# A change to a kernel

A Trainium2 kernel in raw Bass. Each change is traced through the code before it is run; then its result is given, and at the end why.

## The inputs

From the reference program:

~~~python
D_MODEL = 1024
BATCH = 1
SEQ = 256
DEPTH = 4
N_MIXERS = 3
HEAD_DIM = 64
ROT_DIM = HEAD_DIM // 4
ROPE_THETA = 500000.0
NORM_EPS = 1e-6
D_FF = 4 * D_MODEL
DIFF_HEADS = D_MODEL // (2 * HEAD_DIM)
DIFF_QK_WIDTH = DIFF_HEADS * 2 * HEAD_DIM
DIFF_V_DIM = 2 * HEAD_DIM
DIFF_IN = 2 * DIFF_QK_WIDTH + DIFF_HEADS * DIFF_V_DIM
DENSE_Q_BLOCK = 128
MOBA_HEADS = D_MODEL // HEAD_DIM
MOBA_BLOCK = 256
MOBA_TOPK = 3
MOBA_Q_CHUNK = 32
MOBA_IN = 3 * MOBA_HEADS * HEAD_DIM
SWA_HEADS = D_MODEL // HEAD_DIM
SWA_KV_HEADS = SWA_HEADS // 8
SWA_WINDOW = 128
SWA_Q_BLOCK = SWA_WINDOW
SWA_IN = (SWA_HEADS + 2 * SWA_KV_HEADS) * HEAD_DIM
N_DIFF = (DEPTH + 2) // 3
N_MOBA = (DEPTH + 1) // 3
N_SWA = DEPTH // 3
DEPTH_2 = 2
D_MIX = D_MODEL
CONV_WIDTH = D_MIX // 4
CONV_GROUPS = 4
CONV_K = 31
MLA_HEADS = 8
MLA_NOPE = 64
MLA_ROPE = 32
MLA_QK = MLA_NOPE + MLA_ROPE
MLA_V = 64
MLA_WIDTH = MLA_HEADS * MLA_V
Q_LORA = 768
KV_LORA = 256
ROPE_THETA_2 = 10000.0
Q_BLOCK = 128
def setup_inputs(seed=0):
    out = dict(first_inputs(seed))
    for name, value in second_inputs(seed + 1).items():
        if name != "x":
            out[name + "_2"] = value
    return out
def setup_inputs(seed=0):
    import zlib
    import numpy as np
    out = dict(_drawn_inputs(seed))
    spreads = {}
    factors = {'conv_b_2': 4.944,
     'conv_ln_g_2': 4.622,
     'conv_ln_b_2': 8.0,
     'conv_pw_b_2': 6.974,
     'q_norm_g_2': 8.0,
     'kv_norm_g_2': 3.597,
     'qk_q_g_2': 8.0,
     'qk_k_g_2': 8.0,
     'sg_ln_g_2': 8.0,
     'sg_ln_b_2': 8.0,
     'branch_norm_g_2': 2.853}
    for name, (base, spread) in spreads.items():
        noise = np.random.default_rng([zlib.crc32(name.encode()), seed]).standard_normal(out[name].shape)
        drawn = base * np.exp(spread * noise) if base else spread * noise
        out[name] = __import__('jax').numpy.asarray(drawn.astype(out[name].dtype))
    for name, factor in factors.items():
        out[name] = (out[name] * factor).astype(out[name].dtype)
    return out
~~~

## The kernel

This version passes the check below. Parts that the changes do not touch are left out, as marked.

~~~python
import math
from contextlib import ExitStack
import concourse.bass as bass
import numpy as np
from concourse import mybir
FP32 = mybir.dt.float32
FP32R = mybir.dt.float32r
INT32 = mybir.dt.int32
BF16 = mybir.dt.bfloat16
ALU = mybir.AluOpType
ACT = mybir.ActivationFunctionType
AXIS = mybir.AxisListType
P = 128
SEQ, D = 256, 1024
TT = SEQ // P
KT = D // P
FF = 4 * D
DEPTH, DEPTH_2 = 4, 2
HEAD = 64
# ... lines 20 to 23 left out
BANK = 512
SLOT = 4096
CONV_K = 31
# ... lines 27 to 33 left out
QL, KVL = 768, 256
# ... lines 35 to 46 left out
ROWS_A = [("conv_w_2", DEPTH_2 * CONV_K * 2), ("conv_b_2", DEPTH_2 * 2)]
ROWS_B = [("attn_norm_g", DEPTH * KT), ("mlp_norm_g", DEPTH * KT), ("diff_subln_g", 2), ("norm_g_2", DEPTH_2 * KT),
# ... lines 49 to 69 left out
    def one(self, k=1):
        self.n += k
        return self.sem, k
    def after(self, k=1):
        self.n += k
        return self.sem, self.n + self.turn
    def now(self, back=0):
        return self.sem, self.n - back + self.turn
class Tallies:
    def __init__(self, sems):
        self.of = {name: Tally(s) for name, s in sems.items()}
        self.loaded = [self.of[f"raw_loaded{s}"] for s in range(2)]
        self.filled = [self.of[f"filled{p}"] for p in range(10)]
        self.emptied = [self.of[f"emptied{p}"] for p in range(10)]
        self.block = 0
# ... lines 85 to 87 left out
def build(nc, a, out):
    ctx = ExitStack()
    with ctx:
        def sb(name, shape, dt=FP32):
            return ctx.enter_context(nc.sbuf_tensor(name, shape, dt))
        raw = sb("raw", [P, 2, SLOT])
        whi = sb("whi", [P, 2, SLOT], FP32R)
        wlo = sb("wlo", [P, 2, SLOT], FP32R)
        h = sb("h", [P, TT, D])
        xhi = sb("xhi", [P, KT, SEQ], FP32R)
        xlo = sb("xlo", [P, KT, SEQ], FP32R)
# ... lines 99 to 107 left out
        ident = sb("ident", [P, P])
# ... lines 109 to 116 left out
        wsg = sb("wsg", [P, DEPTH_2, 4, P])
# ... lines 118 to 146 left out
        fing = swab[:, 0:D]
# ... lines 148 to 158 left out
        lamv = qT[:, 0:2, :].rearrange("p a (b n) -> p (a b) n", b=2)
        pair = [ctx.enter_context(nc.psum_tensor(f"pair{i}", [P, 2, BANK], FP32)) for i in range(4)]
        sem_names = ["raw_loaded0", "raw_loaded1", "hi_split", "lo_split", "block_used",
                     "filled0", "filled1", "filled2", "filled3", "filled4", "filled5", "filled6", "filled7", "filled8",
# ... lines 163 to 169 stand in the diff
                     "sig_ready", "glu_ready", "channels_ready", "conv_ready", "pool_conv_ready", "shared_key_copied", "heads_squared", "ln_ready", "silu_ready", "zsilu_ready", "qk_ready", "gelu_ready",
                     "vln_ready", "branches_ready", "y_ready", "stored"]
        sems = {n: ctx.enter_context(nc.semaphore(n)) for n in sem_names}
        def tallies():
            return Tallies(sems)
# ... lines 175 to 177 left out
        def after_turns(t, per, count, blocks):
# ... lines 179 to 181 left out
            t.block += (count - 1) * blocks
        MLP_TURN = {"raw_loaded0": 32, "raw_loaded1": 32, "hi_split": 8, "lo_split": 8, "block_used": 8,
                    "emptied0": 1, "emptied1": 1, "ahi_written": 2, "alo_written": 2}
        def slot(buf, s, T, w):
# ... lines 186 to 191 stand in the diff
                plan += [KT * w for _, w in in_blocks(mixer)] + [full] * (2 + 2 * (FF // BANK))
            plan = [(cols, 1) for cols in plan]
            for _ in range(DEPTH_2):
                plan += [(T * w, 1) for _, _, T, w in BLOCKS_2] + [(full, 2), (full, 1)]
            return plan
        def gain(name, layer, n=KT):
            at = ROW_AT[name] + layer * n
            return lambda kt: colsB[:, at + kt:at + kt + 1]
        def gain_latent(layer):
            q, kv = gain("q_norm_g_2", layer, 6), gain("kv_norm_g_2", layer, 2)
            return lambda kt: q(kt) if kt < 6 else kv(kt - 6)
        def gain_branch(layer):
            g = gain("branch_norm_g_2", layer)
# ... lines 205 to 210 left out
        def lanes(ap, shape):
            return ap.to_broadcast(shape)
        def in_blocks(mixer):
            if mixer == "swa":
# ... lines 215 to 220 stand in the diff
            def take(fill, n):
                return sum([fill.pop(0) for _ in range(n)], [])
            def head_pair(h, fill, before, after, half=None, late=()):
                split = list(late) + ([] if half is None else [("split", half)])
                done = [("outputs", h // 2)] if h % 2 and (mixer != "diff" or h == 7) else []
                return ([("scores", h)] + take(fill, before) + [("turn", h)] + split + take(fill, after) + [("mix", h)] + done)
            def normed(q):
                return [("outputs", q)] if mixer == "diff" else []
            both = [("split", 0), ("split", 1)]
            ins = [eighths("in", b) for b in range(len(in_blocks(mixer)))]
            out0, out1 = eighths("out", 0), eighths("out", 1)
            steps = take(ins[0], 8) + both + take(ins[1], 8) + [("rope", 0)]
            if mixer == "swa":
                steps += [("split", 0)] + take(ins[2], 4) + [("heads", 0)] + head_pair(0, ins[2], 2, 0, 1)
# ... lines 235 to 271 left out
        HALF_PAIRS = {4: (1, 0), 5: (1, 1), 6: (2, 0), 7: (2, 1), 8: (3, 0), 9: (3, 1)}
# ... lines 273 to 287 left out
        def heads(mixer, hp, c):
            if mixer == "mla":
                return qT[0:QK2, 2 * hp + c, :], kT[0:QK2, 2 * hp + c, :]
            rows = slice(c * HEAD, (c + 1) * HEAD)
# ... lines 292 to 338 left out
        def pair_tile(p, j):
            if p in HALF_PAIRS:
                p, half = HALF_PAIRS[p]
                return pair[p][:, half, j * SEQ:(j + 1) * SEQ]
            return pair[p][:, j // 2, (j % 2) * SEQ:(j % 2 + 1) * SEQ]
        block = ctx.enter_context(nc.Block())
        emptied_by_layer = []
        @block.scalar
        def _(act):
            t = tallies()
            plan = block_plan()
            def split(some=(0, 1)):
                if not plan:
                    return
                s = t.block % 2
                cols_of, transfers = plan[0]
                if 0 in some:
                    act.wait_ge(*t.loaded[s].after(16 * transfers))
                for half in some:
                    cols = halves(cols_of)[half]
                    act.activation(whi[:, s, cols], raw[:, s, cols], ACT.Copy).then_inc(*t["hi_split"].one())
# ... lines 360 to 365 stand in the diff
                act.wait_ge(*t.filled[p].after())
                for j, kt in enumerate(kts):
                    g = scale_of(kt) if scale_of else 1.0
                    act.activation(x_hi[:, kt, :], pair_tile(p, j), ACT.Copy, scale=g).then_inc(*t["xhi_written"].one())
                t.emptied[p].n += 1
            def sum_squares(parts, at=0, junk=(flat_sm, flat_pT)):
                for n, src in enumerate(parts):
                    if n >= len(junk):
                        act.wait_ge(*t["squares_summed"].now())
                    act.activation(junk[n % len(junk)][:, 0:src.shape[-1]], src, ACT.Square, accum_out=ss[:, at + n:at + n + 1])\
                        .then_inc(*t["squares_summed"].one())
# ... lines 377 to 385 stand in the diff
                    t.emptied[3].n += 1
                for _ in range(waiting):
                    split()
                sum_squares([h[:, tt, :] for tt in range(TT)])
                if root:
                    roots(TT)
            def results(p, dst, w, scale):
                if p == 2:
                    for tt in range(TT):
                        used(1)
                        m = act.activation(dst(tt), pair[p][:, tt, 0:w], ACT.Copy, scale=scale(tt))
# ... lines 397 to 400 left out
            def queries_out(mixer, g):
                rows = QK2 if mixer == "mla" else P
                p, pk = head_pairs_of_banks(mixer, g)
                act.wait_ge(*t.filled[p].after())
                act.activation(qT[0:rows, 4 * g:4 * g + 4, :], pair[p][0:rows, :, :].rearrange("p b (j n) -> p (b j) n", j=2),
                               ACT.Copy).then_inc(*t.emptied[p].one())
# ... lines 407 to 418 left out
            def probs_out(mixer, hp):
                p = score_pair(mixer, hp)
                if mixer == "diff":
                    act.wait_ge(*t.filled[p].after())
                    act.activation(pT[:, hp % 2, 0, :], pair[p][:, 0, 0:384], ACT.Copy).then_inc(*t.emptied[p].one())
# ... lines 424 to 426 left out
            def outputs(mixer, q):
                p = outputs_at(q)
                if mixer == "diff":
                    act.wait_ge(*t.filled[p].after())
                    parts = [(tt, j) for tt in range(TT) for j in range(2)]
# ... lines 432 to 509 left out
            def second(layer):
                norm(gain("norm_g_2", layer), fresh=layer == 0, waiting=1 if layer else 0)
                act.wait_ge(*t["rstd_ready"].after())
                for step in second_steps():
# ... lines 514 to 520 left out
                    elif what == "conv_in":
                        act.wait_ge(*t.filled[0].after())
                        act.activation(ypad[:, 1, CONV_K - 1:], pair[0][:, 0, SEQ:], ACT.Copy).then_inc(*t["channels_ready"].one())
                        act.activation(ypad[:, 0, CONV_K - 1:], pair[0][:, 0, 0:SEQ], ACT.Copy).then_inc(*t.emptied[0].one())
                    elif what == "latents":
# ... lines 526 to 531 left out
                        act.activation(kfull[:, :, :].rearrange("p t (h d) -> p t h d", d=QK2)[:, :, :, NOPE:QK2],
                                       lanes(kr, [P, TT, H2, ROPE2]), ACT.Copy).then_inc(*t["shared_key_copied"].one())
# ... lines 534 to 577 left out
                    elif what == "y":
                        g = gain_branch(layer)
                        if n == 0:
                            turn_split(range(0, 2), 8, g)
                            turn_split(range(2, 4), 9, g)
                        else:
                            turn_split(range(4, 8), 0, g)
                    elif what == "out_results":
                        used()
                    elif what == "split":
                        split((n,))
                    else:
                        mix_tokens("mla", [step])
                if layer == DEPTH_2 - 1:
# ... lines 592 to 598 stand in the diff
                    act.dma_start(tile_at[ROW_AT[name]:ROW_AT[name] + n, :], flat.rearrange("(r p) -> r p", p=P))\
                        .then_inc(*t["rows_loaded"].one(16))
            act.wait_ge(*t.filled[2].after())
            act.activation(colsA[:, :], pair[2][:, 0, 0:N_ROWS_A], ACT.Copy)
# ... lines 603 to 617 stand in the diff
                norm(gain("mlp_norm_g", layer), root=False)
                mlp()
            used()
            t.emptied[2].n += 1
            t.emptied[3].n += 1
# ... lines 623 to 627 left out
            split()
            for layer in range(DEPTH_2):
                second(layer)
        @block.tensor
        def _(pe):
            t = tallies()
            def free(p):
                for q in (p,) + SHARED_WITH[p]:
                    if t.emptied[q].n:
                        pe.wait_ge(*t.emptied[q].now())
                t.emptied[p].n += 1
            def products(dst, x, w, first, last):
                (x_hi, x_lo), (w_hi, w_lo) = x, w
# ... lines 641 to 656 stand in the diff
                        open_layer(u)
                    tt, k = units[u]
                    tok = slice(tt * P, (tt + 1) * P)
                    m = products(pair[p][:, tt, 0:w], (x[0][:, k0 + k, tok], x[1][:, k0 + k, tok]),
                                 (w_hi[:, k, :], w_lo[:, k, :]), k == 0, k == T - 1)
                    if k == T - 1:
                        m.then_inc(*t["block_used"].one())
                if some[-1] == n - 1:
                    t.block += 1
            def open_layer(u):
                if u in (0, 8):
                    pe.wait_ge(*t["bank_split"].after())
                elif u in (2, 10):
                    turned(u // 8)
                elif u == 4:
                    turn_stream(1)
            def turn_stream(half, fresh=False):
                if not fresh:
                    pe.wait_ge(*t.emptied[2 + half].now())
                turn(range(4 * half, 4 * half + 4), half, h_tile)
            BY_COLUMNS = [(n, tt, f) for n in range(2) for tt in range(TT) for f in range(4)]
            BY_FEATURES = sorted(BY_COLUMNS, key=lambda u: u[2] // 2)
            def accumulate(x_hi, x_lo, first, last, order, eighth=None, closing=False, operand=None, tiles=range(4)):
# ... lines 680 to 683 left out
                for u in some:
                    n, tt, f = order[u]
                    if u == 0:
                        pe.wait_ge(*t["lo_split"].after(2))
# ... lines 688 to 694 left out
                    cols, tok = slice(n * BANK, (n + 1) * BANK), slice(tt * P, (tt + 1) * P)
# ... lines 696 to 703 left out
            def turn(kts, p, tile):
# ... lines 705 to 708 left out
                m.then_inc(*t.filled[p].one())
            def turned(*pairs):
                for p in pairs:
                    pe.wait_ge(*t.emptied[p].now())
            def turn_heads(mixer, g):
# ... lines 714 to 717 left out
                rows = QK2 if mixer == "mla" else P
                for p, tiles, tile in zip(head_pairs_of_banks(mixer, g), (range(4 * g, 4 * g + 4), turned_keys(mixer, g)),
# ... lines 720 to 726 left out
                    m.then_inc(*t.filled[p].one())
            def scores(mixer, hp):
# ... lines 729 to 742 left out
                m.then_inc(*t.filled[p].one())
            def turn_probs(mixer, hp):
# ... lines 745 to 747 left out
                free(p)
                for c in range(1 if mixer == "diff" else 2):
                    for at, _, _ in PBLOCKS:
                        m = pe.transpose(pair[p][:, c, at:at + P], sm[:, hp % 2, c, at:at + P], ident[:, :])
                m.then_inc(*t.filled[p].one())
            def mix_values(mixer, hp):
                pe.wait_ge(*t.emptied[score_pair(mixer, hp)].now())
                j, b = hp % 4, hp % 2
                if b == 0:
                    free(outputs_at(hp // 2))
# ... lines 758 to 760 left out
                for c in range(1 if mixer == "diff" else 2):
                    for qt in range(TT):
                        at = (j % 2) * SEQ + qt * P + c * V2
                        for col, _, kt in [x for x in PBLOCKS if x[1] == qt]:
                            m = pe.matmul(pair[1][:, j // 2, at:at + w], pT[:, b, c, col:col + P], values(mixer, hp, c, kt),
                                          start=kt == 0, stop=kt == qt)
                if b == 1:
                    m.then_inc(*t.filled[outputs_at(hp // 2)].one())
# ... lines 769 to 775 stand in the diff
                        scores(mixer, n)
                    elif what == "turn":
                        turn_probs(mixer, n)
                    elif what == "mix":
# ... lines 780 to 783 left out
                    elif what == "out":
                        out_part(n, lambda u: turned(features_at(mixer, 2 * n + u // 8)) if u % 8 == 0 else None, eighth[0])
            def mlp(closing):
                def up(j, opening=False):
                    pe.wait_ge(*t["lo_split"].after(2))
                    free(j % 2)
                    s = t.block % 2
                    w_hi, w_lo = slot(whi, s, KT, BANK), slot(wlo, s, KT, BANK)
                    units = [(f, k) for f in (0, 2, 1, 3) for k in range(KT)]
                    if opening:
                        units.sort(key=lambda u: (u[0] % 2, u[1] // (KT // 2) if u[0] % 2 == 0 else 0))
                    for u, (f, k) in enumerate(units):
                        if opening and u == 0:
                            t["bank_split"].n += 1
                        elif opening and u > 2:
                            open_layer(u)
                        cols = slice(f * P, (f + 1) * P)
# ... lines 801 to 819 left out
            def block_products(layer, b, eighth):
                weights, _, T, w = BLOCKS_2[b]
                if weights == "w_in_2":
                    token_major(2 + b % 2, T, w, 0, eighth, opening=b == 0)
                elif eighth in (None, 0):
                    k0 = QL // P if weights == "w_ukv_2" else 0
# ... lines 826 to 828 left out
            def second(layer):
                for step in second_steps():
# ... lines 831 to 833 left out
                    elif what == "conv_in":
# ... lines 835 to 840 left out
                        m.then_inc(*t.filled[0].one())
# ... lines 842 to 846 left out
                    elif what == "conv_norm":
# ... lines 848 to 854 left out
                        m.then_inc(*t.filled[4].one())
# ... lines 856 to 861 left out
                    elif what == "sgu_mix":
                        pe.wait_ge(*t["vln_ready"].after())
                        free(8)
                        for tt in range(TT):
                            for g in range(4):
                                m = pe.matmul(pair[3][:, 0, tt * SGW + g * 64:tt * SGW + (g + 1) * 64], wsg[:, layer, g, :],
                                              qkv[:, tt, V0 + g * 64:V0 + (g + 1) * 64], start=True, stop=True)
                        m.then_inc(*t.filled[8].one())
# ... lines 870 to 876 left out
                    elif what == "out":
                        if step[2] == 0:
                            turned(*((8, 9) if n == 0 else (0,)))
                        accumulate(xhi, xlo, n == 0, n == 1, BY_COLUMNS, step[2], n == 1 and layer < DEPTH_2 - 1,
                                   tiles=range(4 * n, 4 * n + 4))
                    else:
# ... lines 883 to 905 stand in the diff
            pe.wait_ge(sems["h_ready"], 1)
            turn_stream(0, fresh=True)
            for layer in range(DEPTH_2):
                second(layer)
                emptied_by_layer.append({p: t.emptied[p].n for p in (2, 3)})
        @block.vector
        def _(dve):
            t = tallies()
            plan = block_plan()
# ... lines 915 to 919 left out
            def split(some=(0, 1)):
                if not plan:
                    return
                s = t.block % 2
                for half in some:
                    cols = halves(plan[0][0])[half]
                    dve.wait_ge(*t["hi_split"].after())
                    dve.tensor_tensor(wlo[:, s, cols], raw[:, s, cols], whi[:, s, cols].bitcast(FP32), ALU.subtract)\
                        .then_inc(*t["lo_split"].one())
# ... lines 929 to 934 stand in the diff
                t.filled[p].n += 1
                for j, kt in enumerate(kts):
                    if j % 2 == 0:
                        dve.wait_ge(*t["xhi_written"].after(2))
                    g = scale_of(kt) if scale_of else 1.0
                    m = dve.scalar_tensor_tensor(out=x[1][:, kt, :], in0=pair_tile(p, j), scalar=g,
                                                 in1=x[0][:, kt, :].bitcast(FP32), op0=ALU.mult, op1=ALU.subtract)
                    if by_bank and j == 1:
                        m.then_inc(*t["bank_split"].one())
                m.then_inc(*t.emptied[p].one())
            def variances(widths, root=True, at=0):
                some = slice(at, at + sum(n for n, _ in widths))
                dve.wait_ge(*t["squares_summed"].after(some.stop - some.start))
                for n, w in widths:
                    m = dve.tensor_scalar(var[:, at:at + n], ss[:, at:at + n], 1.0 / w, EPS, ALU.mult, ALU.add)
                    at += n
                if root:
                    m.then_inc(*t["var_ready"].one())
                    dve.wait_ge(*t["std_ready"].after())
                    dve.reciprocal(rstd[:, some], std[:, some]).then_inc(*t["rstd_ready"].one())
                    dve.wait_ge(*t["rstd_ready"].now())
# ... lines 956 to 967 stand in the diff
            def results(p, dst, w, scale):
                if p == 3:
                    for tt in range(TT):
                        used(1)
                        m = dve.tensor_scalar(dst(tt), pair[p][:, tt, 0:w], scale(tt), None, ALU.mult)
# ... lines 973 to 976 left out
            def biased_results(n):
                c0, w = in_blocks("swa")[n]
                p = 2 + n % 2
                for tt in range(TT):
                    used(1)
                    m = dve.scalar_tensor_tensor(out=qkv[:, tt, c0:c0 + w], in0=pair[p][:, tt, 0:w], scalar=rstd[:, tt:tt + 1],
                                                 in1=swab[:, c0:c0 + w], op0=ALU.mult, op1=ALU.add)
                m.then_inc(*t.emptied[p].one())
            def rope(view, n, half, cos, sin, place):
                shape = [P, TT, n, half]
                x1, x2 = view(0, half), view(half, 2 * half)
# ... lines 988 to 994 left out
                dve.tensor_tensor(x1, tmp[0], tmp[1], ALU.subtract).then_inc(*t["dve_step"].one())
                return dve.tensor_tensor(x2, tmp[2], tmp[3], ALU.add)
            def rotate(mixer, g):
                dve.wait_ge(*t.emptied[2].now())
                dve.wait_ge(*t.emptied[3].now())
                parts = [(g * BANK, 8)]
# ... lines 1001 to 1017 left out
            def keys_out(mixer, g):
                rows = QK2 if mixer == "mla" else P
# ... lines 1020 to 1023 left out
                if keys:
                    n = len(keys)
                    dve.wait_ge(*t.filled[pk].after())
# ... lines 1027 to 1029 left out
            def shifts(mixer, hp):
                b, p = hp % 2, score_pair(mixer, hp)
                dve.wait_ge(*t.filled[p].after())
                t.emptied[p].n += 1
                for tt, cols in ((0, slice(0, P)), (1, slice(P, 3 * P))):
                    dve.tensor_reduce(mx[:, b, :, tt], pair[p][:, :, cols], AXIS.X, ALU.max).then_inc(*t["dve_step"].one())
# ... lines 1036 to 1061 left out
            def probs_out(mixer, hp):
# ... lines 1063 to 1067 left out
                else:
                    dve.wait_ge(*t.filled[p].after())
                    dve.tensor_copy(pT[:, hp % 2, :, :], pair[p][:, :, 0:384]).then_inc(*t.emptied[p].one())
            def outputs(mixer, q):
# ... lines 1072 to 1083 left out
                dve.wait_ge(*t.filled[p].after())
# ... lines 1085 to 1113 left out
            def roots16(n, w, at=0):
                some = slice(at, at + n)
                dve.tensor_scalar(ss16[:, some], ss16[:, some], 1.0 / w, EPS, ALU.mult, ALU.add).then_inc(*t["sum16_ready"].one())
                dve.wait_ge(*t["std16_ready"].after())
                return dve.reciprocal(rstd16[:, some], std16[:, some])
            def add_out(n):
                cols = slice(n * BANK, (n + 1) * BANK)
                dve.tensor_tensor(h[:, :, cols], pair[2 + n][:, :, :], h[:, :, cols], ALU.add).then_inc(*t.emptied[2 + n].one())
            def add_mlp(n):
                cols = slice(n * BANK, (n + 1) * BANK)
# ... lines 1124 to 1156 left out
            def layer_norm(src, dst, g, b, centred):
# ... lines 1158 to 1163 left out
                dve.tensor_scalar(var[:, 6:6 + TT], bn2[:, :, 1], EPS, None, ALU.add).then_inc(*t["var_ready"].one())
# ... lines 1165 to 1199 left out
            def second(layer):
                norm(gain("norm_g_2", layer), add_out if layer else None)
                dve.wait_ge(*t["spread_loaded"].after(16 * len(SPREAD_2)))
                if layer == 0:
                    chain(dve.memset(ypad[:, :, 0:CONV_K - 1], 0.0))
                for what, n, *rest in second_steps():
# ... lines 1206 to 1221 left out
                    elif what == "conv_norm":
                        dve.wait_ge(*t.filled[4].after())
# ... lines 1224 to 1246 left out
                    elif what == "sgu_gate":
                        dve.wait_ge(*t.filled[8].after())
# ... lines 1249 to 1268 left out
                    elif what == "y":
                        g = gain_branch(layer)
                        if n == 0:
                            turn_split(range(0, 2), 8, g)
                            turn_split(range(2, 4), 9, g)
                        else:
                            turn_split(range(4, 8), 0, g)
                    elif what == "out_results":
                        used()
                    elif what == "split":
                        split((n,))
                    else:
                        mix_tokens("mla", [(what, n, *rest)])
# ... lines 1282 to 1289 stand in the diff
                chain(m)
                for n in range(2):
                    m = dve.tensor_reduce(lams[:, 2 * n:2 * n + 2], lamv[:, 2 * n, :].rearrange("p (s d) -> p s d", d=HEAD),
                                          AXIS.X, ALU.add)
# ... lines 1294 to 1298 left out
                chain(dve.tensor_scalar(turns_of[:, :, :], ang[:, :, :], 1.0 / (2 * math.pi), ROUND, ALU.mult, ALU.add))
                chain(dve.tensor_scalar(turns_of[:, :, :], turns_of[:, :, :], -ROUND, None, ALU.add))
                for part in TURN_PARTS:
                    chain(dve.scalar_tensor_tensor(out=ang[:, :, :], in0=turns_of[:, :, :], scalar=-part, in1=ang[:, :, :],
                                                   op0=ALU.mult, op1=ALU.add))
                chain(dve.tensor_scalar(cos1[:, :, :], ang[:, :, :], math.pi / 2, None, ALU.add))
                chain(dve.tensor_scalar(turns_of[:, :, :], cos1[:, :, :], math.pi, -2 * math.pi, ALU.is_gt, ALU.mult))
                chain(dve.tensor_tensor(cos1[:, :, :], cos1[:, :, :], turns_of[:, :, :], ALU.add))
# ... lines 1307 to 1310 left out
                chain(dve.tensor_tensor(neglam[:, :], lams[:, 2:4], lams[:, 0:2], ALU.subtract))
                for n, layer in enumerate(LAMBDA_INIT):
                    at = ROW_AT["diff_subln_g"] + n
                    dve.tensor_scalar(neglam[:, n:n + 1], neglam[:, n:n + 1], -LAMBDA_INIT[layer], None, ALU.add)\
                        .then_inc(*t["dve_step"].one())
                    dve.tensor_scalar(subg[:, n:n + 1], colsB[:, at:at + 1], 1.0 - LAMBDA_INIT[layer], None, ALU.mult)\
                        .then_inc(*t["params_ready"].one())
# ... lines 1318 to 1326 stand in the diff
            for n in range(2):
                used(1)
                add_mlp(n)
            variances([(TT, D)])
            dve.wait_ge(sems["gains_loaded"], 16)
# ... lines 1332 to 1336 left out
            for layer in range(DEPTH_2):
                second(layer)
            for n in range(2):
                used(1)
                add_out(n)
        @block.sync
        def _(sp):
# ... lines 1344 to 1351 stand in the diff
                n = T // len(parts)
                for i, part in enumerate(parts):
                    sp.dma_start(slot(raw, s, T, w)[:, i * n:(i + 1) * n, :], part).then_inc(*t.loaded[s].one(16))
                t["lo_split"].n += 2
# ... lines 1356 to 1364 stand in the diff
                    load(tiles(w_out[g * BANK:(g + 1) * BANK, :]), 4, D)
            def mlp_loads(w_up, w_down):
                def up(j):
                    load(tiles(w_up[:, bass.ds(j * BANK, BANK)]), KT, BANK)
                def down(j):
                    load(tiles(w_down[bass.ds(j * BANK, BANK), :]), 4, D)
# ... lines 1371 to 1373 left out
                with sp.Fori(0, 3) as i:
                    turns(t, i, MLP_TURN)
                    for b in range(2):
                        up(2 * i + 2 + b)
# ... lines 1378 to 1384 stand in the diff
                loads(mixer, a[f"{name}_w_in"][which], a[f"{name}_w_out"][which])
                mlp_loads(a["mlp_w_up"][layer], a["mlp_w_down"][layer])
            for layer in range(DEPTH_2):
                for weights, c0, T, w in BLOCKS_2:
                    load(tiles(a[weights][layer][:, c0:c0 + w]), T, w)
                w_out = a["w_out_2"][layer]
                load([tiles(w_out[0:CW, :]), tiles(w_out[CW + MLAW:D, :])], 4, D)
                load(tiles(w_out[CW:CW + MLAW, :]), 4, D)
            for n in range(2):
                cols = slice(n * BANK, (n + 1) * BANK)
                sp.wait_ge(sems[f"emptied{2 + n}"], emptied_by_layer[-1][2 + n])
                sp.dma_start(out[0][:, cols].rearrange("(t p) n -> p t n", p=P), h[:, :, cols]).then_inc(*t["stored"].one(16))
            sp.wait_ge(*t["stored"].now())
        @block.gpsimd
        def _(pool):
            t = tallies()
            pool.memset(ident[:, :], 0.0).then_inc(*t["pool_step"].one())
# ... lines 1402 to 1405 left out
            pool.affine_select(out=ident[:, :], in_=ident[:, :], compare_op=ALU.not_equal, fill=1.0, base=0,
# ... lines 1407 to 1415 left out
            for layer in range(DEPTH_2):
                pool.dma_start(wsg[:, layer, :, :], a["sg_w_2"][layer].rearrange("g t s -> t g s"))\
                    .then_inc(*t["mixing_loaded"].one(16))
            pool.dma_start(pos_i[:, :], a["positions"][0].rearrange("(t p) -> p t", p=P),
                           allow_slow_non_contiguous=True).then_inc(*t["params_loaded"].one(16))
            pool.dma_start(inv[:, :], a["inv_freq"].partition_broadcast(P)).then_inc(*t["params_loaded"].one(16))
            for n, key in enumerate(LAMBDAS):
                pool.dma_start(lamv[:, n, :], a[key].rearrange("s d -> (s d)").partition_broadcast(P))\
                    .then_inc(*t["params_loaded"].one(16))
            pool.dma_start(sinks[:, :], a["swa_sinks"][0].partition_broadcast(P)).then_inc(*t["params_loaded"].one(16))
            pool.dma_start(swab[:, :], a["swa_b_in"][0].partition_broadcast(P)).then_inc(*t["params_loaded"].one(16))
            for n, key in enumerate(["cos_2", "sin_2"]):
                pool.dma_start(cs2[:, n, :, :], a[key].rearrange("(t p) n -> p t n", p=P)).then_inc(*t["params_loaded"].one(16))
            pool.wait_ge(*t["mixing_loaded"].now())
            pool.affine_select(out=wsg[:, :, :, :].rearrange("p l g s -> p (l g) s"),
                               in_=wsg[:, :, :, :].rearrange("p l g s -> p (l g) s"), compare_op=ALU.is_ge, fill=0.0, base=0,
                               pattern=[[0, DEPTH_2 * 4], [-1, P]], channel_multiplier=1).then_inc(*t["mixing_masked"].one())
            pool.wait_ge(sems["block_used"], 2 * sum(len(in_blocks(m)) + 2 + 2 * (FF // BANK) for m in MIXERS[:3]))
            pool.dma_start(fing, a["final_norm_g"].partition_broadcast(P)).then_inc(*t["gains_loaded"].one(16))
            for layer in range(DEPTH_2):
                if layer == 0:
                    pool.wait_ge(sems["h_ready"], 1)
                else:
                    for p in (2, 3):
                        pool.wait_ge(sems[f"emptied{p}"], emptied_by_layer[layer - 1][p])
                for name, _ in SPREAD_2:
                    pool.dma_start(param2(name), a[name][layer].partition_broadcast(P)).then_inc(*t["spread_loaded"].one(16))
                pool.wait_ge(*t["channels_ready"].after())
                at = layer * CONV_K * 2 + 1
                for k in range(CONV_K):
                    w, y = colsA[:, at + 2 * k:at + 2 * k + 1], ypad[:, 1, k:k + SEQ]
                    if k == 0:
                        bias = colsA[:, ROW_AT["conv_b_2"] + 2 * layer + 1:ROW_AT["conv_b_2"] + 2 * layer + 2]
                        pool.tensor_scalar(yacc[:, 1, :], y, w, bias, ALU.mult, ALU.add).then_inc(*t["pool_step"].one())
# ... lines 1450 to 1479 left out
~~~

## The check

Each version is built for the chip and then run in the instruction-level simulator with its race detector on. The run must end, and the outputs must be finite and agree with the reference within bounds. A version can fail by a data race, a semaphore race, a deadlock, NaN or inf, wrong values, a read of memory that it has not written, or a refusal by the build. The simulator fills memory that was never written with NaN and refuses most reads of bytes that still belong to an earlier tile.

## Change 1, to the kernel above

~~~diff
--- before.py
+++ after.py
@@ -163,7 +163,7 @@
                      "filled9",
                      "emptied0", "emptied1", "emptied2", "emptied3", "emptied4", "emptied5", "emptied6", "emptied7", "emptied8",
                      "emptied9",
-                     "x_loaded", "params_loaded", "rows_loaded", "mixing_loaded", "gains_loaded", "spread_loaded",
+                     "x_loaded0", "x_loaded1", "first_loaded0", "first_loaded1", "first_loaded2", "first_loaded3", "params_loaded", "rows_loaded", "mixing_loaded", "gains_loaded", "spread_loaded",
                      "pool_step", "consts_made", "mixing_masked", "dve_step", "angles_ready", "sines_ready", "params_ready",
                      "xhi_written", "bank_split", "squares_summed", "var_ready", "std_ready", "rstd_ready", "sum16_ready", "std16_ready",
                      "ahi_written", "alo_written", "roped", "shift_ready", "sink_ready", "p_ready", "rstd16_ready", "h_ready",
@@ -186,6 +186,9 @@
             return buf[:, s, 0:T * w].rearrange("p (t n) -> p t n", t=T)
         def halves(n):
             return [slice(0, n // 2), slice(n // 2, n)]
+        def first_part(i):
+            n = KT * BANK // FIRST_PARTS
+            return slice(i * n, (i + 1) * n)
         def block_plan():
             full, plan = KT * BANK, []
             for mixer in MIXERS:
@@ -215,6 +218,7 @@
                 return [(1024, 256), (0, BANK), (BANK, BANK)]
             return [(part * D + g * BANK, BANK) for g in range(2) for part in range(3)]
         EIGHTHS = 8
+        FIRST_PARTS = 4
         def mixer_steps(mixer):
             def eighths(what, b):
                 return [[(what, b, e)] + ([(what + "_results", b)] if e == EIGHTHS - 1 else []) for e in range(EIGHTHS)]
@@ -360,6 +364,13 @@
                 if 1 in some:
                     plan.pop(0)
                     t.block += 1
+            def split_first(parts):
+                for i in parts:
+                    act.wait_ge(sems[f"first_loaded{i}"], 16)
+                    act.activation(whi[:, 0, first_part(i)], raw[:, 0, first_part(i)], ACT.Copy).then_inc(*t["hi_split"].one())
+                if parts[-1] == FIRST_PARTS - 1:
+                    plan.pop(0)
+                    t.block += 1
             def used(halves_done=2):
                 act.wait_ge(*t["block_used"].after(halves_done))
             def turn_split(kts, p, scale_of, x_hi=xhi):
@@ -377,9 +388,11 @@
             def roots(n, at=0):
                 act.wait_ge(*t["var_ready"].after())
                 act.activation(std[:, at:at + n], var[:, at:at + n], ACT.Sqrt).then_inc(*t["std_ready"].one())
-            def norm(g, root=True, fresh=False, waiting=1):
-                turn_split(range(0, 4), 0, g)
-                turn_split(range(4, 8), 1, g)
+            def norm(g, root=True, fresh=False, waiting=1, launch=False):
+                for half in range(2):
+                    turn_split(range(4 * half, 4 * half + 4), half, g)
+                    if launch:
+                        split_first(range(2 * half, 2 * half + 2))
                 if not fresh:
                     used()
                     t.emptied[2].n += 1
@@ -592,7 +605,7 @@
                     used()
             rows_a = sm[:, 0, 0, 0:P]
             rows_b = sm[0:N_ROWS_B, 0, 1, 0:P]
-            for tile_at, rows in ((rows_a, ROWS_A), (rows_b, ROWS_B)):
+            for tile_at, rows in ((rows_b, ROWS_B), (rows_a, ROWS_A)):
                 for name, n in rows:
                     v = a[name]
                     flat = v.rearrange("a b c -> (a b c)") if len(v.shape) == 3 else v.rearrange("a b -> (a b)")
@@ -603,15 +616,16 @@
             act.activation(colsB[:, :], pair[2][:, 1, 0:N_ROWS_B], ACT.Copy).then_inc(*t.emptied[2].one())
             act.wait_ge(*t.emptied[2].now())
             for layer, mixer in enumerate(MIXERS):
-                norm(gain("attn_norm_g", layer), fresh=layer == 0, waiting=1 if layer else 2)
+                norm(gain("attn_norm_g", layer), fresh=layer == 0, waiting=1 if layer else 0, launch=layer == 0)
                 if layer == 0:
-                    act.wait_ge(*t.filled[3].after())
-                    act.activation(wsg[:, :, :, :].rearrange("p l g t -> p l (g t)"), pair[3][:, :, :], ACT.Copy)\
-                        .then_inc(*t.emptied[3].one())
                     act.wait_ge(*t["angles_ready"].after())
                     act.activation(sin1[:, :, :], sin1[:, :, :], ACT.Sin).then_inc(*t["sines_ready"].one())
                     act.activation(cos1[:, :, :], cos1[:, :, :], ACT.Sin).then_inc(*t["sines_ready"].one())
                     act.activation(lams[:, :], lams[:, :], ACT.Exp).then_inc(*t["sines_ready"].one())
+                    split()
+                    act.wait_ge(*t.filled[3].after())
+                    act.activation(wsg[:, :, :, :].rearrange("p l g t -> p l (g t)"), pair[3][:, :, :], ACT.Copy)\
+                        .then_inc(*t.emptied[3].one())
                 if mixer == "swa":
                     t["rstd_ready"].n += 1
                 mix_tokens(mixer, mixer_steps(mixer), gain_sub(layer // 3) if mixer == "diff" else None)
@@ -641,16 +655,22 @@
                 pe.matmul(dst, x_hi, w_hi, start=first, stop=False)
                 pe.matmul(dst, x_hi, w_lo, start=False, stop=False)
                 return pe.matmul(dst, x_lo, w_hi, start=False, stop=last)
-            def token_major(p, T, w, k0=0, eighth=None, opening=False, x=(xhi, xlo)):
+            def token_major(p, T, w, k0=0, eighth=None, opening=False, x=(xhi, xlo), launch=False):
                 units = [(tt, k) for tt in range(TT) for k in range(T)]
-                if opening:
+                if opening or launch:
                     units.sort(key=lambda u: u[1] // (KT // 2))
                 n = len(units)
                 some = range(n) if eighth is None else range(eighth * n // EIGHTHS, (eighth + 1) * n // EIGHTHS)
                 s = t.block % 2
                 w_hi, w_lo = slot(whi, s, T, w), slot(wlo, s, T, w)
                 for u in some:
-                    if u == 0:
+                    if launch:
+                        if u in (0, n // 2):
+                            pe.wait_ge(*t["bank_split"].after())
+                            pe.wait_ge(*t["lo_split"].after())
+                            if u == 0:
+                                free(p)
+                    elif u == 0:
                         pe.wait_ge(*t["lo_split"].after(2))
                         free(p)
                     if opening:
@@ -769,7 +789,9 @@
             def mix_tokens(mixer, steps, fresh=False):
                 for what, n, *eighth in steps:
                     if what == "in":
-                        token_major(2 + n % 2, KT, in_blocks(mixer)[n][1], 0, eighth[0], opening=n == 0 and not fresh)
+                        token_major(2 + n % 2, KT, in_blocks(mixer)[n][1], 0, eighth[0], opening=n == 0 and not fresh, launch=n == 0 and fresh)
+                        if fresh and (n, *eighth) == (0, EIGHTHS - 1):
+                            turn_mixing()
                     elif what == "heads":
                         turn_heads(mixer, n)
                     elif what == "scores":
@@ -883,23 +905,22 @@
                         if step == ("heads", 0):
                             pe.wait_ge(*t["qk_ready"].after(2))
                         mix_tokens("mla", [step])
+            def turn_mixing():
+                pe.wait_ge(sems["mixing_masked"], 1)
+                free(3)
+                for layer in range(DEPTH_2):
+                    for g in range(4):
+                        m = pe.transpose(pair[3][:, layer, g * P:(g + 1) * P], wsg[:, layer, g, :], ident[:, :])
+                m.then_inc(*t.filled[3].one())
             pe.wait_ge(sems["consts_made"], 7)
+            for half in range(2):
+                pe.wait_ge(sems[f"x_loaded{half}"], 16)
+                turn_stream(half, fresh=True)
             pe.wait_ge(sems["rows_loaded"], 16 * (len(ROWS_A) + len(ROWS_B)))
             free(2)
             pe.transpose(pair[2][:, 0, 0:N_ROWS_A], sm[:, 0, 0, 0:P], ident[:, :])
             pe.transpose(pair[2][:, 1, 0:N_ROWS_B], sm[0:N_ROWS_B, 0, 1, 0:P], ident[0:N_ROWS_B, 0:N_ROWS_B])\
                 .then_inc(*t.filled[2].one())
-            pe.wait_ge(sems["x_loaded"], 16)
-            for half in range(2):
-                turn_stream(half, fresh=True)
-            pe.wait_ge(sems["mixing_masked"], 1)
-            free(3)
-            for layer in range(DEPTH_2):
-                for g in range(4):
-                    m = pe.transpose(pair[3][:, layer, g * P:(g + 1) * P], wsg[:, layer, g, :], ident[:, :])
-            m.then_inc(*t.filled[3].one())
-            turned(0, 1)
-            t["bank_split"].n += 2
             for layer, mixer in enumerate(MIXERS):
                 mix_tokens(mixer, mixer_steps(mixer), fresh=layer == 0)
                 mlp(closing=layer < DEPTH - 1)
@@ -929,6 +950,15 @@
                 if 1 in some:
                     plan.pop(0)
                     t.block += 1
+            def split_first(parts):
+                for i in parts:
+                    dve.wait_ge(*t["hi_split"].after())
+                    m = dve.tensor_tensor(wlo[:, 0, first_part(i)], raw[:, 0, first_part(i)],
+                                          whi[:, 0, first_part(i)].bitcast(FP32), ALU.subtract)
+                m.then_inc(*t["lo_split"].one())
+                if parts[-1] == FIRST_PARTS - 1:
+                    plan.pop(0)
+                    t.block += 1
             def used(halves_done=2):
                 dve.wait_ge(*t["block_used"].after(halves_done))
             def turn_split(kts, p, scale_of, x=(xhi, xlo), by_bank=False):
@@ -956,12 +986,14 @@
                 else:
                     chain(m)
                     chain(dve.reciprocal(rstd[:, some], var[:, some]))
-            def norm(g, add, root=True, waiting=1):
+            def norm(g, add, root=True, waiting=1, launch=False):
                 for n in range(2):
                     if add:
                         used(1)
                         add(n)
                     turn_split(range(4 * n, 4 * n + 4), n, g, by_bank=True)
+                    if launch:
+                        split_first(range(2 * n, 2 * n + 2))
                 for _ in range(waiting):
                     split()
                 variances([(TT, D)], root)
@@ -1282,8 +1314,6 @@
             t.filled[2].n += 1
             dve.wait_ge(*t.emptied[2].after())
             def first_parameters():
-                t.filled[3].n += 1
-                dve.wait_ge(*t.emptied[3].after())
                 dve.wait_ge(sems["params_loaded"], 16 * PARAMS)
                 for n in range(2):
                     m = dve.tensor_tensor(lamv[:, 2 * n, :], lamv[:, 2 * n, :], lamv[:, 2 * n + 1, :], ALU.mult)
@@ -1318,9 +1348,12 @@
                 step()
             for layer, mixer in enumerate(MIXERS):
                 t.lam = layer // 3
-                norm(gain("attn_norm_g", layer), add_mlp if layer else None, waiting=1 if layer else 2)
+                norm(gain("attn_norm_g", layer), add_mlp if layer else None, waiting=1 if layer else 0, launch=layer == 0)
                 if layer == 0:
                     first_parameters()
+                    split()
+                    t.filled[3].n += 1
+                    dve.wait_ge(*t.emptied[3].after())
                 mix_tokens(mixer, mixer_steps(mixer), gain_sub(t.lam) if mixer == "diff" else None)
                 norm(gain("mlp_norm_g", layer), add_out, root=False)
                 mlp()
@@ -1344,8 +1377,8 @@
             t = tallies()
             def load(src, T, w):
                 s = t.block % 2
-                if t.block == 0:
-                    sp.wait_ge(sems["rows_loaded"], 16 * (len(ROWS_A) + len(ROWS_B)))
+                if t.block == 1:
+                    sp.wait_ge(sems[f"first_loaded{FIRST_PARTS - 2}"], 16)
                 if t.block >= 2:
                     sp.wait_ge(*t["lo_split"].now(2))
                 parts = src if isinstance(src, list) else [src]
@@ -1356,9 +1389,19 @@
                 t.block += 1
             def tiles(w):
                 return w.rearrange("(t p) n -> p t n", p=P)
+            def first_loads(block):
+                rows, kts = D // FIRST_PARTS, KT // FIRST_PARTS
+                for i in range(FIRST_PARTS):
+                    sp.dma_start(slot(raw, 0, KT, BANK)[:, i * kts:(i + 1) * kts, :], tiles(block[i * rows:(i + 1) * rows, :]))\
+                        .then_inc(*t[f"first_loaded{i}"].one(16))
+                t["lo_split"].n += 2
+                t.block += 1
             def loads(mixer, w_in, w_out):
                 for n, w in in_blocks(mixer):
-                    load(tiles(w_in[:, n:n + w]), KT, w)
+                    if t.block == 0:
+                        first_loads(w_in[:, n:n + w])
+                    else:
+                        load(tiles(w_in[:, n:n + w]), KT, w)
                 out_loads(w_out)
             def out_loads(w_out):
                 for g in range(2):
@@ -1378,7 +1421,9 @@
                         down(2 * i + 1 + b)
                 after_turns(t, MLP_TURN, 3, 4)
                 down(7)
-            sp.dma_start(h[:, :, :], a["x"][0].rearrange("(t p) n -> p t n", p=P)).then_inc(*t["x_loaded"].one(16))
+            for half in range(2):
+                cols = slice(half * BANK, (half + 1) * BANK)
+                sp.dma_start(h[:, :, cols], a["x"][0][:, cols].rearrange("(t p) n -> p t n", p=P)).then_inc(*t[f"x_loaded{half}"].one(16))
             for layer, mixer in enumerate(MIXERS):
                 which = layer // 3
                 name = {"diff": "diff", "moba": "moba", "swa": "swa"}[mixer]
~~~

### Trace

1. Hunks in order.
- Semaphores: `x_loaded` becomes `x_loaded0/1`, and `first_loaded0..3` are added.
- `first_part(i)` is a 1024-column slice of slot 0, with `FIRST_PARTS = 4`.
- ACT: `split_first` writes whi slot 0 and increments hi_split. `norm` gains `launch`. The row DMA order into `sm` is swapped. In layer 0 the wsg copy from pair[3] moves behind the sines and a `split()`.
- PE: `token_major` gains `launch`. `turn_mixing` moves behind block 0. The h transposes come before the row transposes. `turned(0, 1)` and `bank_split.n += 2` go.
- DVE: `split_first` writes wlo slot 0 and increments lo_split. `norm` gains `launch`. The emptied[3] wait moves behind `first_parameters` and `split()`.
- SP: `first_loads` makes four DMAs into raw slot 0. Block 1 waits on first_loaded2 and the rows_loaded wait goes. x is loaded in two column halves.

2. Do shapes and bytes of the first block agree? Depth 4 puts diff at layers 0 and 3, so block 0 is 512 wide and KT*BANK = 4096. In `first_loads`, rows = 256 and kts = 2. The source `tiles(block[256i:256(i+1), :])` is [128, 2, 512], and the destination is k-tiles 2i and 2i+1, columns 1024i to 1024i+1023. `first_part(i)` gives the same columns. i = 0, 1 cover k 0..3; i = 2, 3 cover k 4..7. All of slot 0 is written.

3. Are raw reads ordered? ACT has `act.wait_ge(sems[f"first_loaded{i}"], 16)` before each Copy. Each of these semaphores gets exactly one DMA of 16, so no other increment can meet the wait. DVE reads raw and whi after `hi_split.after()`, values 1, 2, 3, 4, which match ACT's four increments.

4. Do later counts drift? hi_split now gains 4 for block 0 instead of 2, on ACT's and DVE's tallies alike. The printed users are those two, and the loop turns are relative. lo_split: DVE increments once per pair of parts, 2 in total. SP adds `n += 2`; PE takes `.after()` twice. raw_loaded0 is no longer raised for block 0: SP does not call `.one(16)` on it there, and ACT does not call `.after(16)`. The next slot 0 block is block 2, which waits for 16 and receives 16. Both plan lists pop once and `t.block` becomes 1, so `split()` uses slot 1 with raw_loaded1 at 16.

5. Raw slot 0 refill: at SP block 2, lo_split.n is 4 and `now(2)` gives 2, meaning both halves of block 0 are subtracted. ACT's reads precede those through hi_split. The refill is safe.

6. PE launch: does bank_split cover enough of xhi and xlo? DVE raises it at `j == 1`, so value 1 covers only kt 0 and 1. The ordinary opening adds `turned(u // 8)` at u 2 and 10; launch has no such wait. Units sorted by k // 4 are u 0..3 = tt0 k0..3, u 4..7 = tt1 k0..3, u 8..15 = k 4..7. So u = 2 reads kt 2. The other wait at u = 0 is `lo_split.after()`, value 1. DVE raises lo_split in `split_first(range(0, 2))`, issued after the whole `turn_split` of kt 0..3. The Trainium skill's tensor page gives VectorE a strict FIFO queue, and this kernel already signals through only the last of several DVE writes (`m.then_inc(*t.emptied[p].one())`). So lo_split >= 1 covers xlo 0..3, and xhi 0..3 through `xhi_written.after(2)` twice.

7. Second half: u = 8 is `n // 2`, in eighth 4. It waits for bank_split 2 and lo_split 2; the latter follows `turn_split` of kt 4..7 and parts 2, 3. The bank_split tally ends at 2, as the removed `+= 2` left it. block_used is raised at u = 11 and 15, twice. Each tt accumulates in its own bank of pair[2], with start at k 0 and stop at k 7, so interleaving clears no open group.

8. Removed `turned(0, 1)`: who protects pair[0] and pair[1] on reuse? The printed `free` waits for the emptied tally. The inside of `turn` is left out. Besides, lo_split 2 follows both DVE emptied increments in queue order, and ACT's reads precede them, so block 0 itself gives the same ordering.

9. pair[2]: the rows are transposed after `free(2)`, ACT copies them out and raises emptied[2] to 1, and the launch `free(2)` waits for that 1. Closed.

10. pair[3]: `turn_mixing` runs after ("in", 0, 7). It waits for mixing_masked, then `free(3)` with tally 0. ACT waits on filled[3], copies to wsg and raises emptied[3] to 1. Block 1 on pair[3] waits for that 1 in `free(3)`. DVE waits for the same 1 before its `results` raises emptied[3], so the increments stay ordered. wsg is overwritten only after PE's transposes.

11. Can this wait in a circle? ACT: transposed halves with first splits, squares, roots, angles_ready, sines, split of block 1, then filled[3]. DVE: the same halves, variances, `first_parameters` (raises angles_ready, uses the sines), split of block 1, emptied[3]. PE: x halves, rows, block 0, turn_mixing. Block 0 needs only the split_first results, which neither engine puts behind filled[3]. SP's block 1 needs only first_loaded2. The pool's mask does not wait for PE in the printed lines. No cycle appears.

12. Moved PE transposes: h_tile's body is left out. `turn(range(4 * half, 4 * half + 4), half, h_tile)` takes kt 4*half..4*half+3, which are columns 512*half onward, exactly the half that x_loaded{half} covers. ident is guarded by consts_made. ACT's squares read all of h after filled[0] and filled[1], which follow both x waits.

13. What did the removed waits protect? `sm` holds the rows; ACT scribbles on flat_sm only after filled[2], waited first. SP's rows_loaded wait guarded raw, which holds no rows. DVE's emptied[3] wait preceded lamv and angle work; those views carry no pair[3] or wsg data in the printed lines, although some angle buffers' declarations are left out. Swapping the row DMAs leaves the total in rows_loaded unchanged, and PE waits for all of it.

14. Scope: `turn_mixing` is defined before the layer loop runs, and `FIRST_PARTS` before any call. Five more semaphores bring the list to 75, below the 256 on the core, of which some are reserved. An x_loaded use in an unseen line would fail the build; none is visible.

15. Weighing: no fault was found. The riskiest new access is PE reading xhi/xlo kt 2 and 3 behind a bank_split that covers only kt 0 and 1; `pe.wait_ge(*t["lo_split"].after())`, raised behind the full `turn_split` in DVE's queue, closes it. The forecast is a pass.

Verdict before the run: it passes the check (chance of passing: 88 in 100).

### Result

The version passed the check. It also gave the right result on a Trainium2 chip.

## Why change 1 passed

A near version failed with a semaphore race:

~~~text
SemaphoreRace: PE (I-1415) waits for semaphore $125 x_loaded >= 16, which can be met by SP (I-10448) (incremented it to 16) and also by SP (I-10449) (incremented it to 32): on hardware the wait may pass after either.
~~~

From that version to this one:

~~~diff
--- before.py
+++ after.py
@@ -164,5 +164,5 @@
                      "emptied0", "emptied1", "emptied2", "emptied3", "emptied4", "emptied5", "emptied6", "emptied7", "emptied8",
                      "emptied9",
-                     "x_loaded", "params_loaded", "rows_loaded", "mixing_loaded", "gains_loaded", "spread_loaded",
+                     "x_loaded0", "x_loaded1", "first_loaded0", "first_loaded1", "first_loaded2", "first_loaded3", "params_loaded", "rows_loaded", "mixing_loaded", "gains_loaded", "spread_loaded",
                      "pool_step", "consts_made", "mixing_masked", "dve_step", "angles_ready", "sines_ready", "params_ready",
                      "xhi_written", "bank_split", "squares_summed", "var_ready", "std_ready", "rstd_ready", "sum16_ready", "std16_ready",
@@ -367,8 +367,7 @@
             def split_first(parts):
                 for i in parts:
-                    act.wait_ge(sems["raw_loaded0"], 16 * (i + 1))
+                    act.wait_ge(sems[f"first_loaded{i}"], 16)
                     act.activation(whi[:, 0, first_part(i)], raw[:, 0, first_part(i)], ACT.Copy).then_inc(*t["hi_split"].one())
                 if parts[-1] == FIRST_PARTS - 1:
-                    t.loaded[0].n += 16 * FIRST_PARTS
                     plan.pop(0)
                     t.block += 1
@@ -916,5 +915,5 @@
             pe.wait_ge(sems["consts_made"], 7)
             for half in range(2):
-                pe.wait_ge(sems["x_loaded"], 16 * (half + 1))
+                pe.wait_ge(sems[f"x_loaded{half}"], 16)
                 turn_stream(half, fresh=True)
             pe.wait_ge(sems["rows_loaded"], 16 * (len(ROWS_A) + len(ROWS_B)))
@@ -1380,5 +1379,5 @@
                 s = t.block % 2
                 if t.block == 1:
-                    sp.wait_ge(sems["raw_loaded0"], 16 * (FIRST_PARTS - 1))
+                    sp.wait_ge(sems[f"first_loaded{FIRST_PARTS - 2}"], 16)
                 if t.block >= 2:
                     sp.wait_ge(*t["lo_split"].now(2))
@@ -1391,8 +1390,17 @@
             def tiles(w):
                 return w.rearrange("(t p) n -> p t n", p=P)
+            def first_loads(block):
+                rows, kts = D // FIRST_PARTS, KT // FIRST_PARTS
+                for i in range(FIRST_PARTS):
+                    sp.dma_start(slot(raw, 0, KT, BANK)[:, i * kts:(i + 1) * kts, :], tiles(block[i * rows:(i + 1) * rows, :]))\
+                        .then_inc(*t[f"first_loaded{i}"].one(16))
+                t["lo_split"].n += 2
+                t.block += 1
             def loads(mixer, w_in, w_out):
                 for n, w in in_blocks(mixer):
-                    rows = D // FIRST_PARTS if t.block == 0 else D
-                    load([tiles(w_in[k:k + rows, n:n + w]) for k in range(0, D, rows)], KT, w)
+                    if t.block == 0:
+                        first_loads(w_in[:, n:n + w])
+                    else:
+                        load(tiles(w_in[:, n:n + w]), KT, w)
                 out_loads(w_out)
             def out_loads(w_out):
@@ -1416,5 +1424,5 @@
             for half in range(2):
                 cols = slice(half * BANK, (half + 1) * BANK)
-                sp.dma_start(h[:, :, cols], a["x"][0][:, cols].rearrange("(t p) n -> p t n", p=P)).then_inc(*t["x_loaded"].one(16))
+                sp.dma_start(h[:, :, cols], a["x"][0][:, cols].rearrange("(t p) n -> p t n", p=P)).then_inc(*t[f"x_loaded{half}"].one(16))
             for layer, mixer in enumerate(MIXERS):
                 which = layer // 3
~~~

The easiest place to break is the start, where one DMA became two for x and four for block 0, each part waited for separately. `first_loaded{i}` and `x_loaded{half}` get one increment of 16 each, so `pe.wait_ge(sems[f"x_loaded{half}"], 16)` can be met by its own half alone.

The near version put both x halves on `x_loaded` and waited for `16 * (half + 1)`. The message names SP I-10448 and I-10449: PE's wait for 16 can be met by either. The Trainium skill's DMA page gives the chip's reason: engines finish independently, and two in-flight DMAs sharing a semaphore can fill the count early. PE could then transpose columns of h that had not landed. Block 0 had the same form, `raw_loaded0` at `16 * (i + 1)`. The message does not name it, so that it would also be refused is likely, not run.

The early start of the products holds too. `bank_split` comes at `j == 1`, but `pe.wait_ge(*t["lo_split"].after())` needs an increment that DVE issues after all four tiles of `turn_split`, and `hi_split` orders ACT's and DVE's pieces. On pair[2], `free(2)` waits for `emptied2` to reach 1, after the row copies.

The trace in hindsight. The forecast was right. Step 3 decided it for block 0: "exactly one DMA of 16". For x, the pair in the message, step 12 checks only which columns each half covers and never that each `x_loaded{half}` has one increment.

Step 11 is false at "Block 0 needs only the split_first results": it also waits for `bank_split`, raised in `turn_split`, and through `free(2)` for `emptied2` at 1, hence for the rows. None of these stands behind filled[3], so its conclusion holds.

Steps 8, 12 and 13 lean partly on left-out lines (`turn`, h_tile, angle buffers). The simulator pass settles those doubts for the checker, and the chip run gave the right result.

To carry over. When one DMA is split into parts that are waited for separately, check that each part has its own semaphore, or that each later part's increment is ordered after the wait or after the increments that the wait counts; otherwise cumulative thresholds of 16 on a shared one can be met by a later part.
